# A change to a kernel

A Trainium2 kernel in raw Bass. Each change is traced through the code before it is run; then its result is given, and at the end why.

## The inputs

From the reference program:

~~~python
D_MODEL = 1024
BATCH = 1
SEQ = 256
DEPTH = 1
CHUNK = 64
Q_BLOCK = 128
N_MEM = 256
MIX_WIDTH = D_MODEL
FOX_WIDTH = MIX_WIDTH // 2
HGRN_WIDTH = MIX_WIDTH - FOX_WIDTH
FOX_HEAD_DIM = 64
FOX_HEADS = FOX_WIDTH // FOX_HEAD_DIM
HGRN_KEY_DIM = 128
HGRN_HEADS = HGRN_WIDTH // HGRN_KEY_DIM
HGRN_VAL_DIM = HGRN_WIDTH // HGRN_HEADS
X_HEADS = 4
X_HEAD_DIM = D_MODEL // X_HEADS
D_FF = 4 * D_MODEL
EPS = 1e-6
SPLITS = (FOX_WIDTH, FOX_WIDTH, FOX_WIDTH, FOX_HEADS, HGRN_WIDTH, HGRN_WIDTH, HGRN_WIDTH, HGRN_WIDTH)
IN_COLS = sum(SPLITS)
MEM_TOKENS = 256
N_MEM_HEADS = 4
DH_MEM = 128
MEM_WIDTH = N_MEM_HEADS * DH_MEM
N_DIFF_HEADS = 8
DH_DIFF = 64
DIFF_Q_WIDTH = N_DIFF_HEADS * 2 * DH_DIFF
DIFF_V_WIDTH = N_DIFF_HEADS * 2 * DH_DIFF
POOL_WINDOWS = (2, 4, 8, 16)
POOL_GROUPS = len(POOL_WINDOWS)
POOL_GROUP_WIDTH = 128
POOL_WIDTH = POOL_GROUPS * POOL_GROUP_WIDTH
N_BRANCHES = 3
D_FF_2 = 2816
CONV_WIDTH = 3
NORM_EPS = 1e-6
_drawn_inputs = setup_inputs
def setup_inputs(seed=0):
    out = dict(first_inputs(seed))
    for name, value in second_inputs(seed + 1).items():
        if name != "x":
            out[name + "_2"] = value
    return out
def setup_inputs(seed=0):
    import zlib
    import numpy as np
    out = dict(_drawn_inputs(seed))
    spreads = {}
    factors = {'norm_mix_g': 2.892,
     'hgrn_lb_logits': 8.0,
     'hgrn_norm_g': 5.323,
     'norm_x_g': 8.0,
     'norm_mem_g': 8.0,
     'lambda_q1_2': 64.0,
     'lambda_k1_2': 3.225,
     'lambda_q2_2': 22.04,
     'norm_mem_2': 8.0,
     'conv_b_2': 3.411,
     'norm_ff_g': 8.0,
     'lambda_k2_2': 8.0,
     'subln_g_2': 8.0,
     'pool_scale_2': 8.0}
    for name, (base, spread) in spreads.items():
        noise = np.random.default_rng([zlib.crc32(name.encode()), seed]).standard_normal(out[name].shape)
        drawn = base * np.exp(spread * noise) if base else spread * noise
        out[name] = __import__('jax').numpy.asarray(drawn.astype(out[name].dtype))
    for name, factor in factors.items():
        out[name] = (out[name] * factor).astype(out[name].dtype)
    return out
~~~

## The kernel

This version passes the check below. Parts that the changes do not touch are left out, as marked.

~~~python
from contextlib import ExitStack
import concourse.bass as bass
from concourse import mybir
F32 = mybir.dt.float32
F32R = mybir.dt.float32r
U32 = mybir.dt.uint32
BF16 = mybir.dt.bfloat16
ALU = mybir.AluOpType
ACT = mybir.ActivationFunctionType
AX = mybir.AxisListType.X
P = 128
D = 1024
# ... lines 13 to 30 left out
def plan(w):
    slabs, first = [], {}
    def cols(name, wt, c0, n, nk=8, c=256, evac="act", k0=0):
        first[name] = len(slabs)
        for j in range(n):
            ap = wt[k0 * P:(k0 + nk) * P, c0 + j * c:c0 + (j + 1) * c].rearrange("(k p) c -> p k c", p=P)
            slabs.append(("T", ap, nk, c, evac))
# ... lines 38 to 73 left out
    cols("pb", w["w_pool_branch_2"], 0, 2, nk=4, c=512, evac="dve")
    cols("mb", w["w_mem_branch_2"], 0, 2, nk=4, c=512, evac="dve")
# ... lines 76 to 83 left out
def two_blocks(nc, w, out):
# ... lines 85 to 98 left out
    with ExitStack() as ctx:
# ... lines 100 to 188 left out
        tb = ctx.enter_context(nc.psum_tensor("tb", [P, 4, 512], F32))
# ... lines 190 to 196 left out
        hi_ready, lo_ready, slab_done = sem("hi_ready"), sem("lo_ready"), sem("slab_done")
        act_emptied, dve_emptied = sem("act_emptied"), sem("dve_emptied")
        x_in = [sem(f"x_in{q}") for q in range(4)]
        first_rows_in, first_half_hi, first_half_lo = sem("first_rows_in"), sem("first_half_hi"), sem("first_half_lo")
# ... lines 201 to 207 left out
        fil = sems("fil", "t hi lo")
# ... lines 209 to 220 left out
        FILL, g0 = {}, 0
        BY_TILE = ("h1", "h2", "x2", "h4")
        for name, n in (("x", 4), ("mem", 4), ("mem2", 4), ("rec", 2), ("h1", 8), ("h2", 8), ("x2", 8), ("a", 4), ("h4", 8)):
            FILL[name] = (g0, n)
# ... lines 225 to 246 left out
        def slab(t, n, nk):
            return t[:, n % RING, :nk * slabs[n][3]].rearrange("p (k c) -> p k c", k=nk)
        def fill_steps(name):
            g0, n = FILL[name]
            if name not in BY_TILE:
                return [(g0 + g + 1, g, slice(0, T)) for g in range(n)]
            return [(g0 + 4 * t + g + 1, g, slice(t * P, t * P + P)) for t in range(TT) for g in range(4)]
# ... lines 254 to 273 left out
        def _(sp):
            def load(n, src=None, wait=None):
                if n >= RING:
                    sp.wait_ge(lo_ready, n - RING + 1 if wait is None else wait)
                _, ap, nk, c, _ = slabs[n]
                dst, src = slab(raw, n, nk), ap if src is None else src
# ... lines 280 to 325 left out
        def _(pool):
# ... lines 327 to 343 left out
            def diagonal(name, t):
                if DG[name] and t == 0:
                    pool.wait_ge(fil["t"], sum(FILL[[m for m in DG if DG[m] == DG[name] - 2][0]]))
# ... lines 347 to 364 left out
                    link(pool.tensor_scalar(both, m, EPS, both, ALU.mult, ALU.add))
                    pool.tensor_tensor(rs[:, k:k + 2, t], rs[:, k:k + 2, t], half_neg[:, 0:2], ALU.pow).then_inc(nrm["rs"], 1)
                    diagonal("x2", t)
            rms("x")
            for m in range(1, 8):
                half = 1 << (m - 1)
                n = P // (2 * half)
                t = lvl[:, m - 1, :].rearrange("p (g r u) -> p g r u", r=2, u=half)[:, :, 1, :]
                link(pool.memset(t, 1.0))
                select(t, [[-2 * half, n], [0, half]], 0, 1, ALU.is_ge, 0.0)
                select(t, [[2 * half, n], [0, half]], half - 1, -1, ALU.is_ge, 0.0)
            pool.sem_inc(consts_ready, 1)
            pool.wait_ge(fil["t"], FILL["x"][0] + 4)
            pool.dma_start(xn[:, :, :], w["mem"].rearrange("(t p) c -> p t c", p=P)).then_inc(mem_in, 16)
            rms("mem")
            pool.wait_ge(fil["t"], FILL["mem"][0] + 4)
            pool.dma_start(xn[:, :, :], w["mem_2"].rearrange("(t p) c -> p t c", p=P)).then_inc(mem2_in, 16)
            rms("mem2")
            pool.wait_ge(hg["kk"], 2)
            pool.wait_ge(hg["qs"], 2)
            for m in range(1, LEVELS):
                pool.wait_ge(hg["e"], m)
                z = lvl_view(dz[:, m % 2, :], m)
                pool.tensor_tensor(z[:, :, 0, :], z[:, :, 0, :], lvl_view(kk[:, :], m)[:, :, 0, :], ALU.mult)
                pool.tensor_tensor(z[:, :, 1, :], z[:, :, 1, :], lvl_view(qs[:, :], m)[:, :, 1, :], ALU.mult)\
                    .then_inc(hg["z"], 1)
            pool.wait_ge(hg["ss"], 1)
            link(pool.tensor_scalar(small[:, 8:16], small[:, 0:8], 1.0 / P, EPS, ALU.mult, ALU.add))
            pool.tensor_tensor(small[:, 8:16], small[:, 8:16], half_neg[:, 0:8], ALU.pow).then_inc(hg["rs"], 1)
            rms("h1")
            rms("h2")
            pool.dma_start(gbc[:, :], w["final_norm_g"].rearrange("(a c) -> a c", a=1).broadcast_to([P, D])
                           ).then_inc(gfin_in, 16)
            rms_twice("h3")
            pool.dma_start(pw[:, :, :], w["pool_w_2"][0].rearrange("g c d -> c g d")).then_inc(pw_in, 16)
            pool.memset(upad[:, :, 0:PAD], 0.0)
            pool.memset(uw[:, :, 0:PAD], 0.0)
            for c0, base in ((0, 0), (P, P), (2 * P, 0)):
                pool.iota(ndist[:, c0:c0 + P], [[1, P]], base=-base, channel_multiplier=-1,
                          allow_small_or_imprecise_dtypes=True)
            link(pool.iota(rcnt[:, :], [[1, PAD]], base=1, channel_multiplier=0, allow_small_or_imprecise_dtypes=True))
            select(ndist[:, 0:P], [[-1, P]], 0, 1, ALU.is_ge, NEG)
            select(ndist[:, 256:384], [[-1, P]], 0, 1, ALU.is_ge, NEG)
            link(pool.tensor_tensor(rcnt[:, :], rcnt[:, :], half_neg[:, :], ALU.pow))
            link(pool.tensor_tensor(rcnt[:, :], rcnt[:, :], rcnt[:, :], ALU.mult))
            pool.sem_inc(consts_ready, 1)
            pool.wait_ge(act_emptied, act_evacs[first["up"] + 1])
            for g, win in enumerate(POOL_W):
                src, width, b = upad[:, g, :], 1, 0
                while width < win:
                    dst = uw[:, b, :]
                    link(pool.tensor_tensor(dst[:, PAD:], src[:, PAD:], src[:, PAD - width:PAD + T - width], ALU.add))
                    src, width, b = dst, 2 * width, 1 - b
                n = win - 1
                dst = uw[:, b, :]
                pool.tensor_scalar(dst[:, PAD + n:], src[:, PAD + n:], 1.0 / win, 0.0, ALU.mult, ALU.add)
                link(pool.tensor_tensor(dst[:, PAD:PAD + n], src[:, PAD:PAD + n], rcnt[:, 0:n], ALU.mult))
                link(pool.tensor_tensor(upad[:, g, PAD:], dst[:, PAD:], upad[:, g, PAD:], ALU.subtract))
            pool.sem_inc(pl["ready"], 1)
            pool.wait_ge(oss, 1)
            link(pool.tensor_scalar(small[:, 32:48], small[:, 16:32], 1.0 / P, EPS, ALU.mult, ALU.add))
            pool.tensor_tensor(small[:, 32:48], small[:, 32:48], half_neg[:, :], ALU.pow).then_inc(ors, 1)
            pool.wait_ge(df["scores"], 8)
            pool.dma_start(gpost[:, :], w["norm_mix_post_2"].broadcast_to([P, D])).then_inc(gpost_in, 16)
            rms("mix")
            rms("h4")
            pool.dma_start(gpost[:, :], w["norm_ffn_post_2"].broadcast_to([P, D])).then_inc(gpost2_in, 16)
            rms("end")
        @block.tensor
        def _(pe):
            def mm3(o, a_hi, a_lo, b_hi, b_lo, start, stop):
                pe.matmul(o, a_hi, b_hi, start=start, stop=False)
                pe.matmul(o, a_hi, b_lo, start=False, stop=False)
                return pe.matmul(o, a_lo, b_hi, start=False, stop=stop)
            def split_ready(n, value=None):
                pe.wait_ge(hi_ready, n + 1 if value is None else value)
                pe.wait_ge(lo_ready, n + 1 if value is None else value)
            def emptied(n):
                if slabs[n][4] == "act":
                    pe.wait_ge(act_emptied, act_evacs[n])
# ... lines 445 to 460 stand in the diff
                b_hi, b_lo = slab(whi, n, 4), slab(wlo, n, 4)
                for t in range(TT):
                    o = acc[:, pair, t, :]
                    for k in range(4):
                        a = (k0 + k, slice(t * P, t * P + P))
                        last = mm3(o, hi[:, a[0], a[1]], lo[:, a[0], a[1]], b_hi[:, k, :], b_lo[:, k, :],
                                   k0 + k == 0, k0 + k == 7)
                last.then_inc(slab_done, 1)
            def row_slab(n, hi, lo, k0, nk_all):
                split_ready(n)
                b_hi, b_lo = slab(whi, n, 2), slab(wlo, n, 2)
                for t in range(TT):
                    for c in range(2):
                        o = acc[:, c, t, :]
                        for k in range(2):
                            a = slice(t * P, t * P + P)
                            last = mm3(o, hi[:, k0 + k, a], lo[:, k0 + k, a], b_hi[:, k, c * 512:c * 512 + 512],
                                       b_lo[:, k, c * 512:c * 512 + 512], k0 + k == 0, k0 + k == nk_all - 1)
                        if n in PARTS and (t, c) != (1, 1):
                            last.then_inc(part_done, 1)
                last.then_inc(slab_done, 1)
            def fill_rows(name, src):
                for count, g, _ in fill_steps(name):
                    if g >= len(BANKS[name]):
                        pe.wait_ge(fil["lo"], count - len(BANKS[name]))
                    o = fill_bank(name, g)
                    for k in range(2):
                        for t in range(TT):
                            last = pe.transpose(o[:, k * T + t * P:k * T + t * P + P],
                                                src[:, t, (g * 2 + k) * P:(g * 2 + k + 1) * P], ident[:, :])
                    last.then_inc(fil["t"], 1)
            def fill_norm(name, src):
                g0 = FILL[name][0]
                if g0:
                    pe.wait_ge(fil["lo"], g0)
                for t in range(TT):
                    pe.wait_ge(nrm["dg"], DG[name] + t + 1)
                    for g in range(4):
                        if name in BY_TILE and t:
                            pe.wait_ge(fil["lo"], g0 + g + 1)
                        for k in range(2):
                            f = 2 * g + k
                            last = pe.matmul(fill_bank(name, g)[:, k * T + t * P:k * T + t * P + P], src[:, t, f * P:f * P + P],
                                             dg[:, t, :], start=True, stop=True)
                        if name in BY_TILE or t:
                            last.then_inc(fil["t"], 1)
            def filled(name):
                g0, n = FILL[name]
                pe.wait_ge(fil["hi"], g0 + n)
                pe.wait_ge(fil["lo"], g0 + n)
            def keep_clock(n):
                for _ in range(n):
                    pe.transpose(tb[:, 3, 0:P], ident[:, :], ident[:, :])
            pe.wait_ge(consts_ready, 1)
            pe.wait_ge(first_rows_in, 32)
            pe.transpose(acc[:, 0, 0, 0:16], fs[0:16, 0, 0:P], ident[0:16, 0:16]).then_inc(cols_t, 1)
# ... lines 517 to 523 stand in the diff
                    emptied(n - 2)
                if n == 1:
                    filled("x")
                t_slab(n, XHI["x"], XLO["x"], n % 2, fresh=None if n else "x")
                if n == 1:
                    pe.wait_ge(rows_in, 16 * 12)
                    pe.transpose(acc[:, 0, 1, 0:NC0], fs[0:NC0, 0, 0:P], ident[0:NC0, 0:NC0])
                    for i in range(2):
                        last = pe.transpose(acc[:, 0, 1, NC0 + 66 * i:NC0 + 66 * i + 66], fs[0:66, 0, P * (i + 1):P * (i + 2)],
                                            ident[0:66, 0:66])
                    last.then_inc(cols_t, 1)
                if n == 4:
                    pe.wait_ge(mem_in, 16)
                    fill_norm("mem", xn)
            pe.wait_ge(cols_ready, 2)
            for j, name in enumerate(("fv", "gi", "gg")):
                if name == "gi":
                    pe.wait_ge(fil["lo"], FILL["mem"][0] + 4)
                elif name == "gg":
                    emptied(first["fv"] + 1)
                for k in range(2):
                    half_slab(first[name] + k, XHI["x"], XLO["x"], 4 * k, j % 2)
            def fox_scores(i):
                if i == 0:
                    emptied(first["fk"] + 1)
                    pe.wait_ge(fx["F"], 1)
                    pe.wait_ge(fil["lo"], FILL["mem"][0] + 4)
                pe.wait_ge(fox["read"], i) if i else None
                p0, c = (i % 2) * 64, i // 2
                for o, s, t in ((tb[:, 2, 0:P], P, 0), (tb[:, 2, P:384], T, 1)):
                    pe.matmul(o, ident[:, i:i + 1].broadcast_to([P, P]), negF[:, 0:s], start=True, stop=False)
                    last = pe.matmul(o, fqT[p0:p0 + 64, c, t * P:t * P + P], fkT[p0:p0 + 64, c, 0:s], start=False, stop=True)
                last.then_inc(fox["scores"], 1)
            def fox_transpose(i):
                pe.wait_ge(fox["p"], i + 1)
                if i:
                    pe.wait_ge(fox["pvlo"], i)
                for b in range(3):
                    last = pe.transpose(tb[:, 3, b * P:b * P + P], fs[:, i % 2, b * P:b * P + P], ident[:, :])
                last.then_inc(fox["pt"], 1)
            def fox_values(i):
                pe.wait_ge(fox["ptc"], i + 1)
                if i == 0:
                    emptied(first["fv"] + 1)
                p0 = (i % 2) * 64
                o, pt = tb[p0:p0 + 64, 3, :], fpt[:, i % 2, :]
                v = slice(i * 64, i * 64 + 64)
                pe.matmul(o[:, 0:P], fv[:, 0, v], pt[:, 0:P], start=True, stop=True)
                pe.matmul(o[:, P:T], fv[:, 0, v], pt[:, P:T], start=True, stop=False)
                pe.matmul(o[:, P:T], fv[:, 1, v], pt[:, T:384], start=False, stop=True).then_inc(fox["pv"], 1)
            def hg_products(m):
                if m == 0:
                    pe.wait_ge(hg["kk"], 2)
                    pe.wait_ge(hg["qs"], 2)
                    emptied(first["gi"] + 1)
                else:
                    pe.wait_ge(hg["z"], m)
                    pe.wait_ge(hg["merged"], m)
                z = dz[:, m % 2, :]
                a, b = (kk, qs) if m == 0 else (z, z)
                for i in range(HG_H):
                    if m == LEVELS - 1:
                        last = pe.matmul(acc[:, 1, 0, i * P:i * P + P], z[:, i * T:i * T + P],
                                         z[:, i * T + P:i * T + T], start=True, stop=True)
                        continue
                    for t in range(TT):
                        s = slice(i * T + t * P, i * T + t * P + P)
                        if m == 0:
                            last = pe.matmul(acc[:, 1, t, i * P:i * P + P], a[:, s], b[:, s], start=True, stop=True)
                        else:
                            last = pe.matmul(acc[:, 1, t, i * 64:i * 64 + 64], a[:, s], lvl_view(b[:, s], m)[:, :, 1, :],
                                             start=True, stop=True)
                last.then_inc(hg["prod"], 1)
            def hg_out():
                pe.wait_ge(hg["merged"], LEVELS)
                for i in range(HG_H):
                    v = slice(i * P, i * P + P)
                    pe.matmul(acc[:, 1, 0, v], am[:, i, :], gi[:, 0, v], start=True, stop=True)
                    pe.matmul(acc[:, 1, 1, v], am[:, 8 + i, :], gi[:, 0, v], start=True, stop=False)
                    last = pe.matmul(acc[:, 1, 1, v], am[:, 4 + i, :], gi[:, 1, v], start=False, stop=True)
# ... lines 604 to 606 left out
            for i in range(12):
# ... lines 608 to 619 left out
                elif n < first["vm"]:
                    t_slab(n, mhi, mlo, n % 2, fresh="mem2" if i == 8 else None)
# ... lines 622 to 681 left out
            for j in range(4):
# ... lines 683 to 687 left out
                t_slab(n, XHI["h1"], XLO["h1"], n % 2, fresh=None if j else "h1")
# ... lines 689 to 709 left out
            def t_loop(name, iters, fresh):
                n0 = first[name]
                done = (act_emptied, act_evacs) if slabs[n0][4] == "act" else (dve_emptied, dve_evacs)
                with pe.Fori(0, iters) as i:
                    for u in range(RING):
                        pe.wait_ge(done[0], i * RING + (done[1][n0 + u] - RING))
                        if u == 1:
                            filled(fresh)
                        t_slab(n0 + u, XHI[fresh], XLO[fresh], u, i * RING + (n0 + u + 1), fresh=None if u else fresh)
# ... lines 719 to 729 left out
            for n in range(first["qd"], first["vd"]):
# ... lines 731 to 734 left out
                t_slab(n, XHI["x2"], XLO["x2"], n % 2, fresh=None if n > first["qd"] else "x2")
# ... lines 736 to 759 left out
            def diff_values(i):
# ... lines 761 to 763 left out
                v = slice(i * P, i * P + P)
# ... lines 765 to 853 left out
        def _(act):
# ... lines 855 to 859 left out
            def hi(n, value=None):
                if n >= NS:
                    return
                if value is None:
# ... lines 864 to 866 left out
                else:
                    act.wait_ge(raw_landed[n % RING], value[0])
                    act.wait_ge(slab_done, value[1])
                m = slabs[n][2] * slabs[n][3]
                act.activation(whi[:, n % RING, :m], raw[:, n % RING, :m], ACT.Copy).then_inc(hi_ready, 1)
# ... lines 872 to 878 left out
            def sumsq(name, src, quarters=range(4), of=None, counted=None):
                k = NORM[name]
                for q in quarters:
                    if of is not None:
# ... lines 883 to 885 left out
                    count = SS[name] + q if counted is None else counted
# ... lines 887 to 889 left out
                    s = acc[:, c, t, :] if of is not None else quarter(src, q)
                    act.activation(junk[:, :], s, ACT.Square, scale=D ** -0.5, accum_out=ss[:, k, t, c:c + 1]).then_inc(nrm["ss"], 1)
            def fill(name, dst, gain, k0=0, shared=False):
                for count, g, cut in fill_steps(name):
                    act.wait_ge(fil["t"], count)
# ... lines 895 to 899 left out
                    last.then_inc(fil["hi"], 1)
# ... lines 901 to 909 left out
            for s, signal in ((slice(0, SLAB // 2), first_half_hi), (slice(SLAB // 2, SLAB), hi_ready)):
# ... lines 911 to 1218 left out
        def _(dve):
# ... lines 1220 to 1224 left out
            def lo(n, value=None):
                if n >= NS:
                    return
                dve.wait_ge(hi_ready, n + 1 if value is None else value)
                m = slabs[n][2] * slabs[n][3]
                dve.tensor_tensor(wlo[:, n % RING, :m], raw[:, n % RING, :m], whi[:, n % RING, :m].bitcast(F32),
                                  ALU.subtract).then_inc(lo_ready, 1)
            def loop_lo(i, n):
                lo(n, i * RING + (n + 1))
            def fill(name, dst_hi, dst, gain, k0=0, shared=False):
                for count, g, cut in fill_steps(name):
                    dve.wait_ge(fil["hi"], count)
# ... lines 1237 to 1242 left out
                    last.then_inc(fil["lo"], 1)
# ... lines 1244 to 1259 left out
            s = slice(0, SLAB // 2)
            dve.tensor_tensor(wlo[:, 0, s], raw[:, 0, s], whi[:, 0, s].bitcast(F32), ALU.subtract).then_inc(first_half_lo, 1)
            dve.wait_ge(hi_ready, 1)
            s = slice(SLAB // 2, SLAB)
            dve.tensor_tensor(wlo[:, 0, s], raw[:, 0, s], whi[:, 0, s].bitcast(F32), ALU.subtract).then_inc(lo_ready, 1)
# ... lines 1265 to 1276 left out
            for j in range(2):
                dve.wait_ge(act_emptied, act_evacs[A + j])
                for i in range(2):
                    s = slice(j * 512 + i * T, j * 512 + i * T + T)
# ... lines 1281 to 1284 left out
                s = slice(j * 512, j * 512 + 512)
# ... lines 1286 to 1472 left out
                dve.tensor_tensor(dst, sq[:, :], src_hi.bitcast(F32), ALU.subtract).then_inc(ffn["lo"], 1)
# ... lines 1474 to 1582 left out
            def times_gate(n, bank, g, width):
                dve.wait_ge(slab_done, n + 1)
                dve.wait_ge(gates_ready, 4)
                s = slice(g * T, g * T + width)
# ... lines 1587 to 1594 left out
            for j in range(2):
                times_gate(first["mb"] + j, 2 * j, 16 + 4 * j, 1024)
                lo(first["mb"] + j + RING)
                a, b = slice((8 + 4 * j) * T, (12 + 4 * j) * T), slice((16 + 4 * j) * T, (20 + 4 * j) * T)
                link(dve.tensor_tensor(gt[:, a], gt[:, a], gt[:, b], ALU.add))
            for j in range(4):
                times_gate(first["ab"] + j, j % 2, 2 * j, 512)
                a, b = slice(2 * j * T, (2 * j + 2) * T), slice((8 + 2 * j) * T, (10 + 2 * j) * T)
# ... lines 1603 to 1630 left out
            dve.wait_ge(fil["t"], FILL["a"][0] + 4)
# ... lines 1632 to 1695 left out
~~~

## The check

Each version is built for the chip and then run in the instruction-level simulator with its race detector on. The run must end, and the outputs must be finite and agree with the reference within bounds. A version can fail by a data race, a semaphore race, a deadlock, NaN or inf, wrong values, a read of memory that it has not written, or a refusal by the build. The simulator fills memory that was never written with NaN and refuses most reads of bytes that still belong to an earlier tile.

## Change 1, to the kernel above

~~~diff
--- before.py
+++ after.py
@@ -445,16 +445,24 @@
                 else:
                     pe.wait_ge(dve_emptied, dve_evacs[n])
             def t_slab(n, hi, lo, bank, value=None, fresh=None):
-                split_ready(n, value)
+                pe.wait_ge(hi_ready, n + 1 if value is None else value)
                 nk = slabs[n][2]
                 a_hi, a_lo = slab(whi, n, nk), slab(wlo, n, nk)
                 for c in range(slabs[n][3] // P):
                     o = tb[:, bank + c // 2, (c % 2) * T:(c % 2) * T + T]
+                    w = slice(c * P, (c + 1) * P)
+                    for k in range(nk):
+                        if fresh and c == 0 and k % 2 == 0:
+                            pe.wait_ge(fil["hi" if k else "lo"], sum(FILL[fresh]) - 3 + k // 2)
+                        pe.matmul(o, a_hi[:, k, w], hi[:, k, :], start=k == 0, stop=False)
+                    if c == 0:
+                        pe.wait_ge(lo_ready, n + 1 if value is None else value)
+                    for k in range(nk):
+                        pe.matmul(o, a_lo[:, k, w], hi[:, k, :], start=False, stop=False)
                     for k in range(nk):
                         if fresh and c == 0 and k % 2 == 0:
                             pe.wait_ge(fil["lo"], sum(FILL[fresh]) - 3 + k // 2)
-                        last = mm3(o, a_hi[:, k, c * P:(c + 1) * P], a_lo[:, k, c * P:(c + 1) * P],
-                                   hi[:, k, :], lo[:, k, :], k == 0, k == nk - 1)
+                        last = pe.matmul(o, a_hi[:, k, w], lo[:, k, :], start=False, stop=k == nk - 1)
                 last.then_inc(slab_done, 1)
             def half_slab(n, hi, lo, k0, pair):
                 split_ready(n)
@@ -517,7 +525,6 @@
             for q in range(4):
                 pe.wait_ge(x_in[q], 16)
             fill_norm("x", h)
-            pe.wait_ge(first_half_lo, 1)
             A = first["gf"]
             for n in range(A, first["fv"]):
                 if n >= 2:
~~~

### Trace

1. The diff, hunk by hunk.
 - Hunk 1, `t_slab`: `split_ready` becomes a wait on `hi_ready` alone. A local `w = slice(...)` is added. The interleaved `mm3` becomes three loops over `k`: whi·hi, wlo·hi, whi·lo. `lo_ready` is waited for after the first loop at `c == 0`. The `fresh` waits now appear in loop one (`fil["lo"]` at k=0, `fil["hi"]` at k=2,4,6) and loop three (`fil["lo"]`). It touches whi, wlo, the `hi` and `lo` operands passed to it, such as XHI/XLO or mhi/mlo, and tb banks `bank + c // 2`.
 - Hunk 2: `pe.wait_ge(first_half_lo, 1)` is removed before the first slab.

2. Is the sum the same? `mm3` issues a_hi·b_hi, a_hi·b_lo, a_lo·b_hi. The new loops give `a_hi·hi`, `a_lo·hi`, `a_hi·lo` over every k, so the 3·nk products are the same. With nk=8 there are 24 matmuls per c. Only the fp32 order changes, a difference of rounding.

3. The flags. `start=k == 0` occurs only in loop one, so the first matmul clears the bits and writes, and 23 accumulate. `stop=k == nk - 1` sits only in loop three. For a 256-wide slab, c=0 uses columns 0:256 and c=1 columns 256:512 of one bank. The Trainium skill's PSUM page says that a start clears the bits of the whole bank but not its data. c=0 has issued its last matmul before c=1 starts, and matmuls run in program order, so no open group is cut.

4. Does the name `w` collide? Outside, `w` is the weight dictionary. The assignment is local to `t_slab`, and nothing in the body reads the dictionary; `slab` and `fill_steps` do not either. `last` is set in loop three on every c, so `last.then_inc(slab_done, 1)` stands on the final matmul.

5. Is the activation hi part written before loop one reads it? For "x", FILL is (0, 4) and `sum(FILL[fresh]) - 3` is 1.
 - k=0 waits `fil["lo"]` ≥ 1. DVE's fill waits `fil["hi"]` ≥ count first, so group 0 (k=0,1) is written in hi too.
 - k=2 waits `fil["hi"]` ≥ 2, k=4 ≥ 3, k=6 ≥ 4, each group carrying two k.
 For "h1", n=8, the base is g0+5. `fill_steps` gives counts g0+4t+g+1, so g0+5 is t=1, g=0, after all of tile 0. k=2 needs g0+6, and k=6 needs g0+8. All 256 columns are present at each k. Counts and groups match.

6. Is the lo part ready in loop three? The waits on `fil["lo"]` are at 1, 2, 3, 4 for "x" and g0+5..g0+8 for the tiled names, ahead of the `lo[:, k, :]` reads. At c=1 no wait is needed, since c=0 took them all.

7. Could loop one write a PSUM bank that DVE still reads? Fills land in `fill_bank(name, g)`, whose banks are in lines left out. The old k=0 matmul wrote `o` after `fil["lo"]` at the base value, before groups 1 to 3 had been split. The new k=0 wait is that same `fil["lo"]` value; it uses "lo", not "hi", precisely where the bank of `o` is first overwritten. Loop one then writes only that same `o`. For c=2,3, bank+1 is reached after every `fil["lo"]` wait. The new code therefore opens no bank before the same fill count as formerly.

8. The delayed `lo_ready` also used to order DVE's earlier work ahead of the first matmul. Does any slab lean on that for its bank? In the first loop, n=0 writes bank 0 under the fil wait; n=1 writes bank 1 after `filled("x")`; n ≥ 2 calls `emptied(n - 2)`, which covers the evacuation of the same n%2 bank. In `t_loop`, `pe.wait_ge(done[0], ...)` precedes each trip. For the 12-trip loop and the h1 and x2 loops, the guard lines are left out. What precedes `lo_ready` in the new code is loop one of c=0 only, so `fill_norm("mem", xn)` after slab 4 keeps its old ordering.

9. Weight buffers. Slab n: whi is read after `hi_ready` ≥ n+1, raised by `hi(n)`. wlo is first read in loop two, after `lo_ready` ≥ n+1. With `value` in the loop, both waits take i*RING + (n0+u+1), as earlier. At c=1 wlo is already covered. Reuse: the ring slot's whi is rewritten after a `slab_done` wait, shown in the looped branch of `hi`; DVE's lo follows `hi_ready`. `slab_done` still follows every read of the slab, because it is attached to the last matmul and matmuls complete in order.

10. The removed wait. ACT writes slab 0 in two halves, signalling `first_half_hi` then `hi_ready`; DVE likewise with `first_half_lo` then `lo_ready`. Formerly the first ACT half was also reachable through DVE. Now PE waits `hi_ready` ≥ 1 before reading all of whi slot 0. Is the first half then complete? The skill describes the ScalarE and VectorE queues as strict FIFO, and the increment is attached to the second half's own instruction, so the first half has finished. The kernel already leans on a last instruction's increment for a pair, as in `last.then_inc(fil["hi"], 1)`. The wlo halves close in the same manner through `lo_ready` ≥ 1. An unwaited `first_half_lo` harms nothing, as this increment by a DVE instruction needs no waiter.

11. Can the new order block? Between the old waits and the new ones PE raises no semaphore inside a slab. The full set required before `slab_done` is the old set plus `fil["hi"]` counts, which `fil["lo"]` already implied. PE can hold up no partner longer than in the old version. Every added wait is a monotone ≥ on a counter that one engine is shown to raise, with no clear printed, so no semaphore race emerges.

12. Operand legality. Stationary slices are `a_hi[:, k, w]`, 128 columns; moving operands are 256 columns; the output is 256 fp32 in half a bank. Shapes and dtypes equal those passed to `mm3`. No space is added.

13. Weighing: the riskiest new access is loop one's write to `o` and read of whi ahead of `lo_ready`. It is closed by `pe.wait_ge(fil["hi" if k else "lo"], ...)` with "lo" at k=0 for the bank, by `hi_ready` for the weights, and by `emptied(n - 2)` in later slabs. What remains is the unseen guards of the middle loops. The version is expected to pass.

Verdict before the run: it passes the check (chance of passing: 91 in 100).

### Result

The version passed the check. It also gave the right result on a Trainium2 chip.

## Why change 1 passed

A near version failed with a data race:

~~~text
PsumBankConflict: PSUM bank conflict (core 0): PE WRITE(tb) and the earlier DVE READ(tb) both use PSUM bank 0, partitions 0-31, and nothing orders them: the earlier instruction is DVE instruction #6 and engine PE is only synchronized with DVE instructions through #1.
[cut]
~~~

From that version to this one:

~~~diff
--- before.py
+++ after.py
@@ -454,5 +454,5 @@
                     for k in range(nk):
                         if fresh and c == 0 and k % 2 == 0:
-                            pe.wait_ge(fil["hi"], sum(FILL[fresh]) - 3 + k // 2)
+                            pe.wait_ge(fil["hi" if k else "lo"], sum(FILL[fresh]) - 3 + k // 2)
                         pe.matmul(o, a_hi[:, k, w], hi[:, k, :], start=k == 0, stop=False)
                     if c == 0:
~~~

The easiest break is the first matmul of a slab with `fresh` set. It writes `o` in `tb`, a bank from which DVE's `fill` still reads the transposed input to form the lo part; the `fill_bank` mapping is not printed, but the message names `tb`, bank 0.

Before the change, `split_ready` and `pe.wait_ge(fil["lo"], ...)` both stood ahead of that write. The change moves the `lo_ready` wait behind loop one and the other `fil["lo"]` waits into loop three. Loop one reads only hi operands, so `fil["hi"]` covers its reads, but ACT raises that count and it says nothing about DVE's read, which comes after it (`dve.wait_ge(fil["hi"], count)`).

The near version waited on `fil["hi"]` at k=0 too. Its run reports PE WRITE(tb) against DVE READ(tb), instruction #6, with PE synchronized only through #1. That DVE read is likely the fill of group 0. Here `fil["hi" if k else "lo"]` selects `fil["lo"]` at k=0, the same count as formerly, so the read is finished before `start=True` writes.

The rule is on the PSUM skill page: two engines must not touch one bank and quadrant at once, and the chip does not arbitrate. The message confirms the pair of accesses.

The trace in hindsight. The forecast was right. Step 7 decided it: it asked whether loop one could write a bank DVE still reads, and closed it with `fil["lo"]` at k=0, the very spot where the near version fails. The counts hold: `sum(FILL["x"]) - 3` is 1, the tiled base is g0+5, and 3·8 is 24 matmuls per `c`. Step 7 rested on the left-out `fill_bank` banks and step 8 on left-out guards in the 12-trip, h1 and x2 loops; the pass settles both for the simulator, and the chip run gave the right result. Step 10's removed `first_half_lo` wait raised no fault either.

To carry over. When a matmul chain is reordered so that its hi products start before the lo operand is ready, check not only which operands each wait covers but also which engine's PSUM read it ordered before the first write. A count raised by ACT does not order a later DVE read of the same bank.
